# A change to a kernel

A Trainium2 kernel in raw Bass. Each change is traced through the code before it is run; then its result is given, and at the end why.

## The inputs

From the reference program:

~~~python
D_MODEL = 1024
BATCH = 1
SEQ = 512
DEPTH = 2
HEAD_DIM = 64
ROPE_DIM = HEAD_DIM // 4
ROPE_THETA = 500000.0
NORM_EPS = 1e-6
Q_BLOCK = 128
D_FF = 4 * D_MODEL
A_HEADS = 8
A_NOPE = HEAD_DIM - ROPE_DIM
A_KV_RANK = 256
IDX_HEADS = 8
IDX_DIM = 64
TOPK_MAX = 256
B_HEADS = 8
C_HEADS = 16
C_KV_GROUPS = 2
C_HPG = C_HEADS // C_KV_GROUPS
CMP_LEN = 32
CMP_STRIDE = 16
CMP_HIDDEN = 2 * HEAD_DIM
SEL_LEN = 64
SEL_N_MAX = 16
WINDOW = 512
N_BRANCH = 3
FORCE_SCORE = 1e4
AB_WIDTHS = (A_HEADS * HEAD_DIM, A_KV_RANK, ROPE_DIM, IDX_HEADS * IDX_DIM, IDX_DIM, IDX_HEADS,
             B_HEADS * HEAD_DIM, B_HEADS * HEAD_DIM, B_HEADS * HEAD_DIM, B_HEADS)
AB_IN = sum(AB_WIDTHS)
C_WIDTHS = (C_HEADS * HEAD_DIM,) + (C_KV_GROUPS * HEAD_DIM,) * 6 + (C_HEADS * N_BRANCH,)
C_IN = sum(C_WIDTHS)
MIX_WIDTH_AB = (A_HEADS + B_HEADS) * HEAD_DIM
MIX_WIDTH_C = C_HEADS * HEAD_DIM
N_EVEN = (DEPTH + 1) // 2
N_ODD = DEPTH // 2
DEPTH_2 = 1
CHUNK = 64
DA_HEADS = 4
DA_HEAD_DIM = 64
def setup_inputs(seed=0):
    out = dict(first_inputs(seed))
    for name, value in second_inputs(seed + 1).items():
        if name != "x":
            out[name + "_2"] = value
    return out
def setup_inputs(seed=0):
    import zlib
    import numpy as np
    out = dict(_drawn_inputs(seed))
    spreads = {}
    factors = {'a_kv_norm': 5.487,
     'a_kidx_norm': 2.954,
     'c_pe_k': 25.96,
     'c_pe_v': 5.017,
     'qn_g_2': 8.0,
     'kn_g_2': 5.425,
     'lam_q1_2': 5.761,
     'lam_k1_2': 5.164,
     'lam_q2_2': 10.753,
     'lam_k2_2': 2.804,
     'subln_g_2': 15.058,
     'sb_out_g_2': 13.511,
     'b_router_g_2': 21.704,
     'b_router_e_2': 23.264,
     'g_ffn_2': 5.74}
    for name, (base, spread) in spreads.items():
        noise = np.random.default_rng([zlib.crc32(name.encode()), seed]).standard_normal(out[name].shape)
        drawn = base * np.exp(spread * noise) if base else spread * noise
        out[name] = __import__('jax').numpy.asarray(drawn.astype(out[name].dtype))
    for name, factor in factors.items():
        out[name] = (out[name] * factor).astype(out[name].dtype)
    return out
~~~

## The kernel

This version passes the check below. Parts that the changes do not touch are left out, as marked.

~~~python
from contextlib import ExitStack
import numpy as np
import concourse.bass as bass
from concourse import mybir
from concourse.alu_op_type import AluOpType as ALU
F32 = mybir.dt.float32
I32 = mybir.dt.int32
U32 = mybir.dt.uint32
ACT = mybir.ActivationFunctionType
AX = mybir.AxisListType
P = 128
T = 512
# ... lines 13 to 15 left out
NB = T // P
D_FF = 4096
FT = D_FF // P
# ... lines 19 to 21 left out
RING = 6
HD = 64
SCALE = HD ** -0.5
ROPE = 16
# ... lines 26 to 35 left out
BUCKETS = 32
LV = 640
# ... lines 38 to 46 left out
CH_2 = CH_M1 + 2 * FT
CH_2O = CH_2 + N_2
N_CH = CH_2O + N_O
MLP = [("up", 0), ("up", 1), ("down", 0), ("up", 2), ("down", 1), ("up", 3), ("down", 2), ("down", 3)]
SCALED = {"ab": 0, "m0": N_AB, "c": N_AB + FT, "m1": N_AB + FT + N_C, "2": N_AB + 2 * FT + N_C, "end": N_AB + 2 * FT + N_C + N_2}
PAIRS = {"ab": 0, "abo": 4, "m0": 8, "h0": 12, "c": 28, "co": 32, "m1": 36, "h1": 40, "2": 56, "2o": 60}
def shape_constants():
# ... lines 54 to 74 left out
    inv = (f(500000.0) ** (-np.arange(0, ROPE, 2, dtype=f) / f(ROPE))).astype(f)
# ... lines 76 to 94 left out
    rel = np.arange(LV) - (T - 1)
# ... lines 96 to 110 left out
        self.at, w = {}, 0
# ... lines 112 to 128 left out
def lay_out(i):
# ... lines 130 to 133 left out
    aq, ckv, akr, aqi, aki, awi, bq, bk, bv, bf = np.cumsum([0, 512, 256, 16, 512, 64, 8, 512, 512, 512])
# ... lines 135 to 171 left out
    row = lambda v: np.broadcast_to(v.reshape(1, -1), (P, v.size))
# ... lines 173 to 188 left out
class Signals(dict):
    def __init__(self, nc, stack):
        self.nc, self.stack = nc, stack
    def new(self, *names):
        for n in names:
            self[n] = self.stack.enter_context(self.nc.semaphore(n))
class Chain:
    def __init__(self, sem):
        self.sem, self.n = sem, 0
    def link(self, ins):
        ins.then_inc(self.sem, 1)
        self.n += 1
        return self.n
class Channel:
    def __init__(self, bank, filled, emptied):
        self.bank, self.filled, self.emptied = bank, filled, emptied
        self.n, self.at = 0, {}
    def end(self, ins, name):
        ins.then_inc(self.filled, 1)
        self.n += 1
        self.at[name] = self.n
class Core:
    def __init__(self, nc, t, cpack, vpack, out, stack):
        self.nc, self.t, self.cpack, self.vpack, self.out, self.stack = nc, t, cpack, vpack, out, stack
        self.pe, self.act, self.dve, self.pool, self.sp = nc.tensor, nc.scalar, nc.vector, nc.gpsimd, nc.sync
# ... lines 214 to 223 left out
    def const(self, name):
        return self.cpack.view(self.consts, name)
    def vec(self, name):
        return self.vpack.view(self.vecs, name)
def signals(k):
    s = k.s
    s.new("x_in0", "x_in1", "x_in2", "x_in3", "vecs_in", "consts_in", "tables_in", *(f"ring_in{j}" for j in range(RING)))
    s.new("gains_in", "eps_ready", "u_ready", "h_ready", "prod_done", "first_out", "shared", "combined", "ws_ready", "us_ready", "scaled")
    s.new("sum_square_g", "sums_ready_g", "fin_log", "fin_sum")
    s.new("act_chain", "dve_chain", "square_ready", "square_used", "root_ready", "sum_square", "sums_ready")
    s.new("filled6", "emptied6", "filled7", "emptied7", "roped")
    s.new("wu_in", "ck_ready", "ki_normed", "gate_abs", "gate_log", "cum_ready", "cum_in")
    s.new("idx_done", "idx_read", "idx_added")
    s.new("lg_done", "masked", "exp_done", "t_done", "turned0", "turned1")
# ... lines 238 to 244 stand in the diff
    nc, sb = k.nc, k.sb
    k.x = sb("x", [P, KT, T])
    k.u = sb("u", [P, KT, T])
# ... lines 248 to 254 left out
    k.vecs = sb("vecs", [P, k.vpack.width])
    k.consts = sb("consts", [P, k.cpack.width])
    k.bank = [k.stack.enter_context(nc.psum_tensor(f"bank{b}", [P, T], F32)).ap() for b in range(8)]
# ... lines 258 to 263 stand in the diff
    k.m1 = [sb(f"first{q}", [P, HT], stack=k.dense) for q in range(2)]
    k.u3 = [sb(f"third{q}", [P, HT], stack=k.dense) for q in range(2)]
    k.us = {}
    with ExitStack() as st:
        soft_buffers(k, st)
        k.y = sb("y_ab", [P, N_AB + 1, T], stack=st)
        k.us["ab"] = quarters(k.eb, 3)
        k.us["abo"] = quarters(k.y[:, BK:BK + 6, :], 3)
        k.wuk = k.et
        k.wuv = k.on2
        k.vb = sb("v_fox", [P, NB, T], stack=st)
        k.vd = sb("v_dsa", [P, NB, T], stack=st)
# ... lines 276 to 281 stand in the diff
    with ExitStack() as st:
        k.um = sb("u_mlp", [P, KT, T], stack=st)
        um = sb("u_mlp_sums", [P, 6, T], stack=st)
# ... lines 285 to 289 left out
    with ExitStack() as st:
        exp_buffers(k, st)
        k.us["c"] = quarters(k.eb, 3)
# ... lines 293 to 296 left out
        k.gt = sb("gates", [P, NB, 48], stack=st)
# ... lines 298 to 308 left out
        k.ceT = [[flat(k.cw1[n][:, 16 * a:16 * a + 16, :]) for a in range(2)] for n in "kv"]
    with ExitStack() as st:
        soft_buffers(k, st)
        k.y2 = sb("y_2", [P, N_2, T], stack=st)
        k.nt = [sb(f"norm_root{b}", [P, T], stack=st) for b in range(2)]
        k.sg = sb("subln_s", [P, 1], stack=st)
        k.gq = sb("gq_s", [P, 1], stack=st)
# ... lines 316 to 322 stand in the diff
    k.yscr = nc.dram_tensor("y_pairs", [4 * T, D // 2], F32, kind="Internal").ap()
    k.scr = nc.dram_tensor("bias_scratch", [4, P * LV], F32, kind="Internal").ap()
def quarters(ap, n):
    return [ap[:, 2 * i:2 * i + 2, :].rearrange("p a (h t) -> p (a h) t", t=HT) for i in range(n)]
def exp_buffers(k, st):
    k.eb = k.sb("exps", [P, 6, T], stack=st)
    k.E = [k.eb[:, b, :] for b in range(6)]
# ... lines 330 to 334 left out
    k.on = [k.on2[:, b, :].rearrange("p (b d) -> p b d", d=P) for b in range(2)]
def program(nc, t, cpack, vpack, out):
    with ExitStack() as stack:
# ... lines 338 to 340 left out
        k.act_own, k.dve_own = Chain(k.s["act_chain"]), Chain(k.s["dve_chain"])
# ... lines 342 to 348 left out
AQ, AQI, BQ, BK, CKV, MI, MF, BV = 0, 4, 8, 12, 16, 18, 19, 20
KC, KS, KW, VC, VS, VW, GL = 8, 9, 10, 11, 12, 13, 14
DQ, DK, DV, SQ, SK, SV = 0, 4, 8, 12, 16, 20
ROPED = {n: i + 1 for i, n in enumerate(
# ... lines 353 to 356 left out
NSA = [(m, x, b) for m in range(8) for x in range(2) for b in range(NB)]
# ... lines 358 to 382 left out
    pe, s, ch = k.pe, k.s, k.ch7
# ... lines 384 to 395 left out
    pe, s, ch = k.pe, k.s, k.ch7
# ... lines 397 to 401 left out
    pe, s, ch = k.pe, k.s, k.ch6
# ... lines 403 to 408 left out
    at = {1: 0, 6: 2, 7: 4, 5: 6, 2: 1, 4: 3, 3: 5} if n in OPENING else {1: 0, 6: 1, 7: 2, 5: 3, 2: 4, 4: 5, 3: 6}
# ... lines 410 to 413 left out
def pe_block(k, c, tile, sums, at=None, order=(0, 1, 2, 3), mid=None):
# ... lines 415 to 423 left out
        for ch in k.channels:
            pe.wait_ge(ch.emptied, ch.n)
    pe.wait_ge(s[f"ring_in{c % RING}"], 16 * (c // RING + 1))
    pe.wait_ge(s[f"ring_in{(c + 1) % RING}"], 16 * ((c + 1) // RING + 1))
# ... lines 428 to 441 left out
        for bank, w, x in four:
# ... lines 443 to 461 left out
def pe_out(k, first, name, order=(0, 1, 2, 3)):
# ... lines 463 to 480 left out
def pe_turn(k, ch, name, tiles):
    pe = k.pe
    pe.wait_ge(ch.emptied, ch.n)
    for m, src in enumerate(tiles):
        ins = pe.transpose(ch.bank[:, m * P:(m + 1) * P], src, k.const("ident"))
    ch.end(ins, name)
def pe_ab_prepare(k):
# ... lines 488 to 490 left out
    pe.wait_ge(s["scaled"], SCALED["m0"])
# ... lines 492 to 504 left out
    for m in range(4):
        ch = k.channels[(m + 1) % 2]
# ... lines 507 to 509 left out
        ch.end(pe.matmul(ch.bank, k.const("sel_rope"), mi, start=False, stop=True), ("k_dsa", m))
    for b in range(NB):
        ch = k.channels[(b + 1) % 2]
# ... lines 513 to 515 left out
        ch.end(ins, ("v_dsa", b))
def pe_index(k):
# ... lines 518 to 521 left out
    for m in range(4):
        if m < 3:
            pe_rope(k, k.channels[m % 2], ("aqi", m + 1), k.y[:, AQI + m + 1, :])
        pe.wait_ge(s["roped"], ROPED["aqi", m])
        q = k.y[:, AQI + m, :]
# ... lines 527 to 534 left out
def pe_soft(k):
    pe, s = k.pe, k.s
    pe.wait_ge(s["idx_read"], 24)
    pe.wait_ge(s["cum_in"], 16 * 16)
    for step in range(len(SOFT) + 4):
# ... lines 540 to 553 stand in the diff
    if n >= 2:
        pe.wait_ge(s["masked"], 2 * (n - 1))
    if kind == "fox":
# ... lines 557 to 583 left out
    pe, s, ch = k.pe, k.s, k.ch6
# ... lines 585 to 594 left out
    pe, s, ch = k.pe, k.s, k.ch7
# ... lines 596 to 601 left out
def pe_c_prepare(k):
    pe, s, y = k.pe, k.s, k.yc
    pe.wait_ge(s["scaled"], SCALED["m1"])
# ... lines 605 to 610 left out
        ch = k.channels[x]
# ... lines 612 to 629 left out
    for step in range(len(NSA) + 5):
        if step < len(NSA):
            pe_nsa_logits(k, step)
        m, at = divmod(step, 8)
# ... lines 634 to 656 left out
def pe_nsa_turn(k, n):
    pe, s = k.pe, k.s
    m, x, b = NSA[n]
    for a in range(2):
        pe.wait_ge(s["c_scaled"], 2 * n + a + 1)
        if n:
            pe.wait_ge(s[f"c_turned{a}"], n)
# ... lines 664 to 666 left out
        ins.then_inc(s["c_t_done"], 1)
def pe_nsa_values(k, n):
    pe, s, ch = k.pe, k.s, k.ch6
    m, x, b = NSA[n]
    for a in range(2):
        pe.wait_ge(s[f"c_turned{a}"], n + 1)
# ... lines 673 to 677 left out
    if x == 1:
        ch.end(ins, ("nsa", m))
    else:
        ins.then_inc(s["c_weighed"], 1)
def pe_cmp_logits(k, m):
    pe, ch = k.pe, k.ch7
# ... lines 684 to 687 left out
    ch.end(ins, ("cmp", m))
def pe_cmp_turn(k, m):
    pe, s, ch = k.pe, k.s, k.ch7
# ... lines 691 to 695 left out
    ch.end(ins, ("cmpT", m))
# ... lines 697 to 703 left out
def pe_norm_tiles(k, name, kinds):
    pe, s = k.pe, k.s
    for i, kind in enumerate(kinds):
        n, ch = len(k.square_free), k.channels[i % 2]
        pe.wait_ge(s["square_ready"], n + 1)
        pe.wait_ge(ch.emptied, ch.n)
        ch.end(pe.matmul(ch.bank, k.const(kind), k.sqp[n % 2], start=True, stop=True), (name, i))
        k.square_free.append((ch.filled, ch.n))
# ... lines 712 to 728 stand in the diff
        if step < len(DA):
            pe_da_logits(k, step)
        if 0 <= step - 2 < len(DA):
# ... lines 732 to 736 left out
def pe_da_logits(k, n):
# ... lines 738 to 741 left out
    for a in range(2):
        r = slice(a * HD, (a + 1) * HD)
        pe.matmul(logits_bank(k, n, a)[:, 0:P * (b + 1)], k.y2[r, DQ + h, b * P:(b + 1) * P], k.y2[r, DK + h, 0:P * (b + 1)],
                  start=True, stop=True).then_inc(s["d_lg_done"], 1)
def pe_da_turn(k, n):
# ... lines 747 to 752 stand in the diff
    for j in range(b + 1):
        ins = pe.transpose(k.bank[4 + n % 2][:, j * P:(j + 1) * P], e[:, j * P:(j + 1) * P], k.const("ident"))
    ins.then_inc(s["d_t_done"], 1)
def pe_da_values(k, n):
    pe, s, ch = k.pe, k.s, k.ch6
# ... lines 758 to 760 left out
    for j in range(b + 1):
        ins = pe.matmul(ch.bank[:, 0:P], k.ET[n % 2][:, j * P:(j + 1) * P], k.vda[:, j, h * P:(h + 1) * P],
                        start=j == 0, stop=j == b)
    ch.end(ins, ("da", n))
def pe_da_store(k, n):
    pe, ch = k.pe, k.ch7
# ... lines 767 to 771 left out
    ch.end(ins, ("da_store", h))
PARTS = [(a, j, T - P * j) for a in range(2) for j in range(NB - 1, -1, -1)]
def pe_sb(k):
    pe, s, y = k.pe, k.s, k.y2
    for m in range(4):
        for i, (a, j, w) in enumerate(PARTS):
# ... lines 778 to 784 left out
        for i, (a, j, w) in enumerate(PARTS):
# ... lines 786 to 797 left out
        for a, ch in enumerate(k.channels):
# ... lines 799 to 814 left out
def scalar_program(k):
# ... lines 816 to 841 left out
    act_norm_tiles(k, "o2", [k.u[:, m, :] for m in range(KT)], [P] * 4 + [HD] * 4, "o_normed")
    act_sum(k, CH_2O, 5, k.um, "g_ffn")
def act_inputs(k, dst, gain, tiles):
    g = k.gfa if gain is None else k.vec(gain)
    for t in tiles:
        k.act.activation(dst[:, t, :], k.x[:, t, :], ACT.Copy, scale=g[:, t:t + 1]).then_inc(k.s["u_ready"], 1)
def act_square_sum(k, nth, i, t):
    act, s = k.act, k.s
    act.wait_ge(s["sums_ready"], 7 * nth + (max(1, i - 2) if i >= 2 else 0))
    act.activation(k.sqp[i % 2], k.x[:, t, :], ACT.Square).then_inc(s["sum_square"], 1)
def act_first(k, c, dst):
    act, s, n = k.act, k.s, c // 2
    act.wait_ge(s["prod_done"], 7 * n + 2)
    act.copy(dst, block_parts(k, n)[1]).then_inc(s["first_out"], 1)
def act_square(k, src):
# ... lines 857 to 859 left out
    act.activation(k.sqp[n % 2], src, ACT.Square).then_inc(k.s["square_ready"], 1)
    k.squares += 1
def act_root(k, name, ch, src, dst, n):
    act = k.act
    act.wait_ge(ch.filled, ch.at[name])
    act.activation(dst, src, ACT.Ln, bias=k.eps[0:dst.shape[0]], scale=1.0 / n).then_inc(ch.emptied, 1)
    act.wait_ge(ch.emptied, ch.at[name])
    act.activation(dst, dst, ACT.Exp, scale=-0.5).then_inc(k.s["root_ready"], 1)
    k.roots += 1
    k.root_at[name] = k.roots
def act_take(k, ch, name, dst, src):
    k.act.wait_ge(ch.filled, ch.at[name])
    k.act.copy(dst, src).then_inc(ch.emptied, 1)
def act_project(k, first, n, y, root):
    for j in range(0, n, 2):
# ... lines 875 to 880 stand in the diff
    act.wait_ge(ch.filled, ch.at["norm_fin"])
    act.activation(log, ch.bank, ACT.Ln, bias=k.eps, scale=1.0 / D).then_inc(ch.emptied, 1)
    act.wait_ge(ch.emptied, ch.at["norm_fin"])
    act.activation(mean, log, ACT.Exp, scale=-1.0).then_inc(s["fin_log"], 1)
    act.wait_ge(k.ch6.emptied, k.ch6.at["norm_a2"])
# ... lines 886 to 888 left out
    k.root_at["norm_a2"] = k.roots + 1
    act.activation(k.sums, log, ACT.Exp, scale=-0.5).then_inc(s["root_ready"], 1)
    k.root_at["norm_fin"] = k.roots = k.roots + 2
def act_sum(k, first, nth, dst, gain):
    act, s = k.act, k.s
    for i in range(N_O // 2):
        c = first + 2 * i
        n = c // 2
        act_first(k, c, k.m1[n % 2])
        for t, at in ((2 * i + 1, 1), (2 * i, 2)):
# ... lines 899 to 901 left out
        for a, t in enumerate((2 * i + 1, 2 * i)):
# ... lines 903 to 905 left out
def act_square_g(k, i, t):
# ... lines 907 to 909 left out
    act.activation(k.sqg[i % 2], k.x[:, t, :], ACT.Square, scale=k.vec("g_fin")[:, t:t + 1]).then_inc(s["sum_square_g"], 1)
def act_mlp(k, first, layer, root):
    act, s = k.act, k.s
    for i, (kind, q) in enumerate(MLP[:-1]):
        for j in range(0, KT, 2):
# ... lines 915 to 920 left out
            if kind == "up":
                for a in (1, 0):
                    act.wait_ge(s["scaled"], SCALED[f"m{layer}"] + KT * q + j + 2 - a)
                    act.activation(k.hs[q % 2][:, j + a, :], k.rc[a], ACT.Square).then_inc(s["h_ready"], 1)
def act_ab_prepare(k):
    act, s, y = k.act, k.s, k.y
    act.wait_ge(s["scaled"], SCALED["m0"])
# ... lines 928 to 936 left out
    for b in (0, 2):
        act_take(k, k.ch7, ("v_fox", b), k.vb[:, b, :], k.ch7.bank)
    act_take(k, k.ch7, "ki", y[:, BV, :], k.ch7.bank)
    for m in (0, 2):
        act_take(k, k.ch7, ("k_dsa", m), k.kd[:, m, :], k.ch7.bank)
    for b in (0, 2):
        act_take(k, k.ch7, ("v_dsa", b), k.vd[:, b, :], k.ch7.bank)
# ... lines 944 to 957 left out
def sized_tile(k, n, b, a):
    at = P * (10 * a + b * (b + 1) // 2)
    return k.eb.rearrange("p b t -> p (b t)")[:, at:at + P * (b + 1)]
# ... lines 961 to 963 left out
def act_exps(k, n, b, masked, done, tile=wide_tile):
    act, s = k.act, k.s
    neg, total, inv = soft_columns(k, n)
    for a in range(2):
        e = tile(k, n, b, a)
        act.wait_ge(s[masked], 2 * n + a + 1)
        act.activation(e, e, ACT.Exp, bias=neg[:, a:a + 1], scale=-1.0, accum_out=total[:, a:a + 1]).then_inc(s[done], 1)
# ... lines 971 to 976 stand in the diff
        if 0 <= n < len(SOFT):
            w = P * (SOFT[n][2] + 1)
            if n:
# ... lines 980 to 985 stand in the diff
            act_take(k, k.ch7, ("store", kind, m), k.u[:, m + (4 if kind == "fox" else 0), :], k.ch7.bank)
def act_c_prepare(k):
    act, s, y = k.act, k.s, k.yc
    wins = y[:, VC, :].rearrange("p (n l) -> p l n", l=CMP_STRIDE)
    act.wait_ge(s["scaled"], SCALED["m1"])
    act.wait_ge(s["win_zero"], 2)
    for a in range(2):
        r = slice(a * HD, (a + 1) * HD)
        act.copy(k.xg["v"][r, 0:16, a, 0:N_CMP], wins[r, :, 0:N_CMP])
        act.copy(k.xg["v"][r, 16:32, a, 0:N_CMP], wins[r, :, 1:N_CMP + 1])
        ins = act.copy(k.xg["v"][r, :, a, N_CMP:32], k.vec("pe_v")[r].unsqueeze(2))
    ins.then_inc(s["win_v"], 1)
    act.wait_ge(k.ch6.emptied, k.ch6.at["gates"])
    act.activation(k.gt, k.gt, ACT.Exp, scale=-1.0).then_inc(s["gates_exp"], 1)
    act.wait_ge(s["win_v"], 1)
    for x, ch in ((0, k.ch7), (1, k.ch6)):
        act_take(k, ch, f"tokens{x}", k.vcs[x].rearrange("p j d -> p (j d)"), ch.bank)
    act.wait_ge(s["hid_z"], 1)
    act.activation(k.hz, k.hz, ACT.Exp, scale=-2.0 * float(np.sqrt(2.0 / np.pi))).then_inc(s["hid_exp"], 1)
def act_nsa(k):
# ... lines 1006 to 1019 stand in the diff
        if 0 <= n < len(NSA) and n % 8 == 7:
            act_take(k, k.ch6, ("nsa", n // 8), k.u[:, n // 8, :], k.ch6.bank)
def nsa_weights_free(k, eng, n):
    m, x, b = NSA[n]
    if b == 0 and m and x == 0:
        eng.wait_ge(k.s["c_weighed"], m)
    if b == 0 and m and x == 1:
        eng.wait_ge(k.ch6.filled, k.ch6.at["nsa", m - 1])
def act_nsa_turned(k, n):
# ... lines 1029 to 1049 stand in the diff
        act.wait_ge(k.ch7.emptied, k.ch7.at["sb_store", 3])
    for i in range(len(tiles) + 1):
        if i < len(tiles):
            act_square(k, tiles[i])
        if i:
            if i >= 3:
                act.wait_ge(s[used], i - 2)
            act_root(k, (name, i - 1), k.channels[(i - 1) % 2], k.channels[(i - 1) % 2].bank, k.nt[(i - 1) % 2], sizes[i - 1])
def act_da(k):
    act, s = k.act, k.s
    for step in range(len(DA) + 4):
# ... lines 1061 to 1063 left out
        if 0 <= n < len(DA) and n % 2 == 0:
            w = P * (DA[n][1] + 1)
            if n >= 2:
                act.wait_ge(k.ch6.filled, k.ch6.at["da", n - 2])
            act.wait_ge(s["d_t_done"], n + 1)
            act.copy(k.ET[0][:, 0:w], k.bank[4][:, 0:w]).then_inc(s["d_turned0"], 1)
        n = step - 4
        if 0 <= n < len(DA) and DA[n][1] == NB - 1:
            act_take(k, k.ch7, ("da_store", DA[n][0]), k.u[:, DA[n][0], :], k.ch7.bank)
# ... lines 1073 to 1095 left out
def vector_program(k):
# ... lines 1097 to 1100 left out
    dve.tensor_tensor(k.gfa, k.vec("g_fin"), k.vec("g_a2"), ALU.mult).then_inc(s["eps_ready"], 1)
# ... lines 1102 to 1108 left out
    dve.wait_ge(s["vecs_in"], 16)
    dve.wait_ge(s["tables_in"], 16)
# ... lines 1111 to 1128 left out
def dve_weights(k, c):
# ... lines 1130 to 1137 left out
    dve.wait_ge(s[f"ring_in{c % RING}"], 16 * (c // RING + 1))
    dve.wait_ge(s[f"ring_in{(c + 1) % RING}"], 16 * ((c + 1) // RING + 1))
# ... lines 1140 to 1178 left out
def dve_outputs(k, c, first, second, mid=None):
    dve, s, own, n = k.dve, k.s, k.dve_own, c // 2
    part, u2, u3 = block_parts(k, n), k.m1[n % 2], k.u3[n % 2]
    dve_shared(k, c, first[:, 0:HT])
    own.link(dve.tensor_tensor(first[:, HT:T], u2, part[5], ALU.add))
# ... lines 1184 to 1188 left out
    k.first_at = own.link(dve.tensor_tensor(first[:, 0:HT], first[:, 0:HT], part[2], ALU.add))
    dve.tensor_tensor(second[:, 0:HT], u3, part[4], ALU.add).then_inc(s["combined"], 1)
def dve_last_output(k, c, first):
    dve, s, n = k.dve, k.s, c // 2
    dve.wait_ge(k.dve_own.sem, k.first_at)
    dve.wait_ge(s["prod_done"], 7 * n + 7)
    dve.tensor_tensor(first[:, HT:T], first[:, HT:T], block_parts(k, n)[3], ALU.add).then_inc(s["combined"], 1)
def dve_take(k, ch, name, dst, src):
    k.dve.wait_ge(ch.filled, ch.at[name])
    k.dve.tensor_copy(dst, src).then_inc(ch.emptied, 1)
def dve_project(k, first, n, y, name):
    dve, s = k.dve, k.s
    for j in range(0, n, 2):
        c = first + j
        dve_weights(k, c + 2)
        dve_outputs(k, c, y[:, j, :], y[:, j + 1, :], (lambda: dve_fin_mean(k)) if name == "norm_a2" and j == 0 else None)
        dve.wait_ge(s["root_ready"], k.root_at[name])
        dve.wait_ge(s["combined"], 2 * (c // 2) + 1)
        dve.tensor_tensor(y[:, j + 1, :], y[:, j + 1, :], k.rs, ALU.mult).then_inc(s["scaled"], 1)
        dve_last_output(k, c, y[:, j, :])
        dve.wait_ge(s["combined"], 2 * (c // 2) + 2)
# ... lines 1210 to 1215 stand in the diff
    dve.wait_ge(s["fin_log"], 1)
    dve.wait_ge(ch.filled, ch.at["norm_a2"])
    dve.tensor_tensor(mean, mean, ch.bank, ALU.mult).then_inc(ch.emptied, 1)
    dve.wait_ge(s["fin_log"], 2)
    dve.tensor_tensor(mean, mean, log, ALU.add).then_inc(s["fin_sum"], 1)
def dve_fin(k):
    dve = k.dve
    for t in range(KT):
        k.dve_own.link(dve.scalar_tensor_tensor(k.x[:, t, :], k.x[:, t, :], k.vec("g_fin")[:, t:t + 1], k.sums, ALU.mult, ALU.mult))
def dve_add(k, c, j):
    dve, s, own, n = k.dve, k.s, k.dve_own, c // 2
    part, u2, u3 = block_parts(k, n), k.m1[n % 2], k.u3[n % 2]
    first, second = k.x[:, j, :], k.x[:, j + 1, :]
    top, bottom = slice(0, HT), slice(HT, T)
    dve.wait_ge(s["first_out"], n + 1)
    dve.wait_ge(own.sem, own.link(dve.tensor_tensor(first[:, top], first[:, top], u2, ALU.add)))
    dve_shared(k, c, u2)
    a = own.link(dve.tensor_tensor(first[:, bottom], first[:, bottom], u2, ALU.add))
# ... lines 1234 to 1237 left out
    own.link(dve.tensor_tensor(first[:, bottom], first[:, bottom], part[5], ALU.add))
# ... lines 1239 to 1242 left out
    own.link(dve.tensor_tensor(first[:, top], first[:, top], part[2], ALU.add))
# ... lines 1244 to 1246 left out
    dve.tensor_tensor(first[:, bottom], first[:, bottom], part[3], ALU.add).then_inc(s["combined"], 1)
# ... lines 1248 to 1263 left out
def dve_mlp(k, first, layer, name):
    dve, s = k.dve, k.s
    behind = None
    for i, (kind, q) in enumerate(MLP[:-1]):
        for j in range(0, KT, 2):
# ... lines 1269 to 1275 left out
            if kind == "up":
# ... lines 1277 to 1280 left out
                dve.scalar_tensor_tensor(k.rc[1], k.rc[1], 0.0, k.rs, ALU.max, ALU.mult).then_inc(s["scaled"], 1)
                dve_last_output(k, c, k.rc[0])
                dve.wait_ge(s["combined"], 2 * (c // 2) + 2)
                dve.scalar_tensor_tensor(k.rc[0], k.rc[0], 0.0, k.rs, ALU.max, ALU.mult).then_inc(s["scaled"], 1)
# ... lines 1285 to 1287 left out
def dve_rope(k, ch, name, src):
    dve, own = k.dve, k.dve_own
# ... lines 1290 to 1292 left out
    dve.wait_ge(ch.filled, ch.at["rope", name])
# ... lines 1294 to 1297 left out
def dve_ab_prepare(k):
    dve, s, y, own = k.dve, k.s, k.y, k.dve_own
    z, a, c = k.gz
    dve.wait_ge(s["scaled"], SCALED["m0"])
    dve.wait_ge(own.sem, own.link(dve.tensor_scalar(z, y[0:8, MF, :], k.vec("b_f")[0:8], None, ALU.add)))
    dve.scalar_tensor_tensor(a, z, -1.0, z, ALU.mult, ALU.min).then_inc(s["gate_abs"], 1)
    dve.wait_ge(k.ch6.filled, k.ch6.at["w_idx"])
# ... lines 1305 to 1312 left out
    dve.scalar_tensor_tensor(mi[0:HD], mi[0:HD], k.vec("g_ki")[0:HD], k.sums[0:HD], ALU.mult, ALU.mult).then_inc(s["ki_normed"], 1)
# ... lines 1314 to 1320 left out
    dve.wait_ge(own.sem, own.link(dve.tensor_tensor_scan(c, k.const("ones")[0:8, 0:1].to_broadcast([8, T]), a, 0.0, ALU.mult, ALU.add)))
# ... lines 1322 to 1355 left out
def dve_masks(k, n, b, mask, done, read, free, scale, tile=wide_tile):
    dve, s, w = k.dve, k.s, P * (b + 1)
    neg, total, inv = soft_columns(k, n)
# ... lines 1359 to 1365 left out
    dve, own = k.dve, k.dve_own
# ... lines 1367 to 1371 left out
        at[b] = own.link(dve.match_replace(scores, top, scores, TAKEN))
    else:
        at[b] = own.link(dve.max(top, scores))
def dve_soft(k):
    dve, s, own = k.dve, k.s, k.dve_own
    top_at, tops = {}, 0
    dve.wait_ge(s["idx_added"], 24)
    for step in range(len(SOFT) + 4):
# ... lines 1380 to 1390 left out
        m, at = divmod(step, 4)
# ... lines 1392 to 1401 left out
        for j, at in ((2, 22), (3, 23), (0, 29), (1, len(SOFT) + 3)):
# ... lines 1403 to 1408 left out
def dve_soft_turned(k, n):
    dve, s = k.dve, k.s
    if 0 <= n < len(SOFT):
        w = P * (SOFT[n][2] + 1)
        neg, total, inv = soft_columns(k, n)
        if n:
            dve.wait_ge(k.ch6.filled, k.ch6.at["soft", n - 1])
# ... lines 1416 to 1418 left out
def dve_soft_out(k, n):
    dve, s, own = k.dve, k.s, k.dve_own
    if 0 <= n < len(SOFT):
        kind, m, b = SOFT[n]
        neg, total, inv = soft_columns(k, n)
        by_head = lambda v: v.rearrange("p (a d) -> p a d", a=2)
        pair = n // NB
        if b == 0 and pair >= 2:
            kind2, m2, b2 = SOFT[NB * (pair - 2)]
            dve.wait_ge(k.ch7.filled, k.ch7.at["store", kind2, m2])
        dve.wait_ge(own.sem, k.inv_at)
        dve.wait_ge(k.ch6.filled, k.ch6.at["soft", n])
        dve.tensor_tensor(by_head(k.on[m % 2][:, b, :]), by_head(k.ch6.bank[:, 0:P]),
                          inv.unsqueeze(2).to_broadcast([P, 2, HD]), ALU.mult).then_inc(k.ch6.emptied, 1)
def dve_c_prepare(k):
    dve, s, y, own = k.dve, k.s, k.yc, k.dve_own
    dve.wait_ge(s["scaled"], SCALED["m1"])
    g = k.gt
    dve.wait_ge(k.ch6.filled, k.ch6.at["gates"])
    dve.tensor_tensor(g, k.ch6.bank.rearrange("p (b f) -> p b f", f=P)[:, :, 0:48],
                      k.vec("b_gate").unsqueeze(1).to_broadcast([P, NB, 48]), ALU.add).then_inc(k.ch6.emptied, 1)
# ... lines 1440 to 1459 left out
    dve_take(k, k.ch6, ("hid", "k"), flat(k.hid[:, 0:2, :]), k.ch6.bank[:, 0:64])
# ... lines 1461 to 1463 left out
    dve.wait_ge(own.sem, own.link(dve.tensor_tensor(hid[:, :, 0:N_CMP], hid[:, :, 0:N_CMP],
                                                    hid[:, :, N_CMP:32].to_broadcast([P, 4, N_CMP]), ALU.add)))
# ... lines 1466 to 1476 left out
    dve.wait_ge(k.ch6.filled, k.ch6.at["k_cmp"])
    dve.tensor_copy(k.kc[0:HD, 0, :], k.ch6.bank[0:HD, 0:32])
    dve.tensor_copy(k.kc[HD:P, 1, :], k.ch6.bank[HD:P, 0:32]).then_inc(k.ch6.emptied, 1)
    dve.wait_ge(k.ch7.filled, k.ch7.at["v_cmp"])
# ... lines 1481 to 1483 left out
def dve_nsa(k):
    dve, s = k.dve, k.s
    for step in range(len(NSA) + 5):
        m, at = divmod(step, 8)
        if step < len(NSA):
            free = (s["c_t_done"], 2 * (step - 4) + 1, 1) if step >= 4 else None
            dve_masks(k, step, NSA[step][2], causal(k, NSA[step][2]), "c_lg_done", "c_masked", free, SCALE, sized_tile)
        if m < 8 and at == 0:
# ... lines 1492 to 1499 stand in the diff
            dve_rope(k, k.ch7, ("cq", m + 1), k.yc[:, m + 1, :])
        if step >= 16 and (step - 16) % 16 == 6:
# ... lines 1502 to 1506 left out
def dve_nsa_scale(k, n):
    dve, s, own = k.dve, k.s, k.dve_own
    m, x, b = NSA[n]
# ... lines 1510 to 1526 stand in the diff
def dve_cmp_logits(k, m):
    dve, s, own, pc = k.dve, k.s, k.dve_own, k.pc
    mx, sm = cmp_columns(k, m)
    dve.wait_ge(k.ch7.filled, k.ch7.at["cmp", m])
# ... lines 1531 to 1534 left out
    dve.tensor_tensor(pc, pc, mx.unsqueeze(2).to_broadcast([P, 8, 32]), ALU.subtract).then_inc(s["cmp_shifted"], 1)
def dve_cmp_weights(k, m):
    dve, s, own, pc = k.dve, k.s, k.dve_own, k.pc
# ... lines 1538 to 1545 left out
    dve.wait_ge(own.sem, own.link(dve.tensor_tensor(by_head(sm), by_head(sm), k.gt[:, :, 6 * m:6 * m + 4:3], ALU.mult)))
    dve.tensor_tensor(pc, pc, sm.unsqueeze(2).to_broadcast([P, 8, 32]), ALU.mult).then_inc(s["cmp_weights"], 1)
def dve_2_prepare(k):
    dve, s, y, own = k.dve, k.s, k.y2, k.dve_own
    dve.wait_ge(s["scaled"], SCALED["end"])
    lam, lt = k.small[:, 400:404], k.ET[0][:, 0:P]
    lv = k.vec("lam").rearrange("p (s x) -> p s x", s=2)
    dve.wait_ge(own.sem, own.link(dve.tensor_tensor(lt, lv[:, 0, :], lv[:, 1, :], ALU.mult)))
# ... lines 1554 to 1574 stand in the diff
def dve_da(k):
    dve, s = k.dve, k.s
    dve.wait_ge(k.dve_own.sem, k.lam_at)
    for step in range(len(DA) + 4):
        if step < len(DA):
            h, b = DA[step]
            free = (s["d_t_done"], step - 2, 0) if step >= 3 else None
            dve_masks(k, step, b, k.bf[:, h, T - P * (b + 1):T], "d_lg_done", "d_masked", free, 1.0)
# ... lines 1583 to 1585 left out
        if 0 <= n < len(DA) and n % 2:
            w = P * (DA[n][1] + 1)
            if n >= 2:
                dve.wait_ge(k.ch6.filled, k.ch6.at["da", n - 2])
# ... lines 1590 to 1592 left out
        if 0 <= n < len(DA):
            h, b = DA[n]
            if b == 0 and h >= 2:
                dve.wait_ge(k.ch7.filled, k.ch7.at["da_store", h - 2])
            dve_take(k, k.ch6, ("da", n), k.on[h % 2][:, b, :], k.ch6.bank[:, 0:P])
def dve_da_mix(k, n):
    dve, s, own = k.dve, k.s, k.dve_own
    h, b = DA[n]
    w = P * (b + 1)
    neg, total, inv = soft_columns(k, n)
    e0, e1 = k.E[(2 * n) % 6][:, 0:w], k.E[(2 * n + 1) % 6][:, 0:w]
    dve.wait_ge(s["d_exp_done"], 2 * n + 2)
    dve.wait_ge(own.sem, own.link(dve.reciprocal(inv, total)))
    dve.wait_ge(own.sem, own.link(dve.tensor_tensor(inv[:, 1:2], inv[:, 1:2], k.small[:, 403:404], ALU.mult)))
    dve.wait_ge(own.sem, own.link(dve.tensor_scalar(e1, e1, inv[:, 1:2], None, ALU.mult)))
    dve.scalar_tensor_tensor(e0, e0, inv[:, 0:1], e1, ALU.mult, ALU.subtract).then_inc(s["d_mixed"], 1)
def dve_sb(k):
    dve, s, own = k.dve, k.s, k.dve_own
# ... lines 1611 to 1626 left out
        for a, ch in enumerate(k.channels):
# ... lines 1628 to 1632 left out
    sp = sp_tile(k, a, j)[:, 0:w]
# ... lines 1634 to 1642 left out
def sync_program(k):
    sp, s, t = k.sp, k.s, k.t
    gains = slice(0, k.vpack.at["b_gate"][0])
    sp.dma_start(k.vecs[:, gains], t["vecs"][:, gains]).then_inc(s["gains_in"], 16)
    for c in range(N_CH):
        if c >= RING:
            free = c - RING
# ... lines 1650 to 1653 left out
        if c == 4:
            first = slice(0, k.cpack.at["rope_c"][0])
            sp.dma_start(k.consts[:, first], t["consts"][:, first]).then_inc(s["consts_in"], 16)
        sp.dma_start(k.ring[c % RING], weights_of(k, c)).then_inc(s[f"ring_in{c % RING}"], 16)
        if c == RING - 1:
            others = slice(k.vpack.at["b_gate"][0], k.vpack.width)
            sp.dma_start(k.vecs[:, others], t["vecs"][:, others]).then_inc(s["vecs_in"], 16)
            rest = slice(k.cpack.at["rope_c"][0], k.cpack.width)
            sp.dma_start(k.consts[:, rest], t["consts"][:, rest]).then_inc(s["tables_in"], 16)
            sp.dma_start(k.wuk, t["w_uk"]).then_inc(s["wu_in"], 16)
            sp.dma_start(k.wuv, t["w_uv"]).then_inc(s["wu_in"], 16)
        if c == CH_ABO + RING - 1:
            sp.wait_ge(s["cum_ready"], 1)
            for h in range(8):
# ... lines 1668 to 1673 stand in the diff
            for n in "vk":
# ... lines 1675 to 1686 stand in the diff
def moe_buffers(k):
    s = k.s
    k.dense.close()
    s.new("router_in", *(f"w_in{j}" for j in range(SLOTS) if j >= len(W_IN) and not 0 <= j - SLOTS + LATE < RING))
    s.new("routed", "route_shifted", "route_exp")
    s.new("h_turned", "h_copied0", "h_copied1", "h_stored", "x_turned", "x_copied0", "x_copied1")
    s.new("counted_in", "counted", "count_ready")
    s.new("w_used", "slots_ready", "meta_done", "idx_ready", "gathered", "g_turned", "g_copied")
    s.new("sig_exp", "sig_log", "sig_ready", "taken", "both", "hid_done", "hid_turned", "hidT_done", "o_done", *(f"scattered{j}" for j in range(SETS)))
    s.new(*(f"pairs_in{b}" for b in range(NB)), "paired", "last_turned", "last_ready", "last_done", "last_out", "out_added", "out_done")
# ... lines 1697 to 1756 left out
    landed, before = piece_in(k, g % SLOTS)
# ... lines 1758 to 1760 left out
    landed, before = piece_in(k, g % SLOTS)
    k.pe.wait_ge(landed, before + 16 * (g // SLOTS + 1))
def moe_sync(k):
    sp, s = k.sp, k.s
# ... lines 1765 to 1801 left out
    before = k.hN[:, 0:n_b + NE]
# ... lines 1803 to 1818 left out
    pe, s, ch = k.pe, k.s, k.ch7
# ... lines 1820 to 1928 left out
def moe_scalar(k):
# ... lines 1930 to 1947 left out
    for e in range(NE + 1):
# ... lines 1949 to 1959 left out
        if e:
            act.wait_ge(s["hid_turned"], e)
            act.copy(k.hT.rearrange("p c a t -> p (c a t)"), k.bank[4][:, 0:2 * P]).then_inc(s["hidT_done"], 1)
# ... lines 1963 to 1968 left out
def act_tokens(k, blocks):
    act, s = k.act, k.s
    for b in blocks:
        for h in range(2):
            act.wait_ge(s["x_turned"], 2 * b + h + 1)
            act.copy(k.xtok[:, b, h * T:(h + 1) * T], k.bank[TOKEN_BANKS[b % 2][h]]).then_inc(s[f"x_copied{h}"], 1)
def up_used(e):
    return TURN[e, 3] + 1
def act_gathered(k, e):
    k.act.wait_ge(k.s["g_turned"], e + 1)
    k.act.copy(k.xT[e % 2].rearrange("p c a t -> p (c a t)"), k.bank[0]).then_inc(k.s["g_copied"], 1)
# ... lines 1980 to 1996 left out
    dve, s, own, j = k.dve, k.s, k.dve_own, e % (2 * SETS)
# ... lines 1998 to 2059 left out
def dve_first_of_equals(k, onehot, values, best, tmp, mr, n):
    dve, own = k.dve, k.dve_own
    bc = lambda v: v.unsqueeze(2).to_broadcast([P, NB, n])
    dve.wait_ge(own.sem, own.link(dve.tensor_tensor(tmp, values, bc(best), ALU.is_equal)))
    dve.wait_ge(own.sem, own.link(dve.tensor_tensor(tmp, tmp, k.const("rev8")[:, 0:n].unsqueeze(1).to_broadcast([P, NB, n]), ALU.mult)))
    dve.wait_ge(own.sem, own.link(dve.tensor_reduce(mr, tmp, AX.X, ALU.max)))
    dve.wait_ge(own.sem, own.link(dve.tensor_tensor(onehot, tmp, bc(mr), ALU.is_equal)))
def dve_route(k):
    dve, s, own = k.dve, k.s, k.dve_own
# ... lines 2069 to 2079 left out
    before = k.hN[:, 0:(NB + 1) * NE].rearrange("p (b e) -> p b e", e=NE)
# ... lines 2081 to 2086 left out
    for b in range(NB):
        scaled = own.link(dve.scalar_tensor_tensor(k.lg[:, b, :], k.bank[b][:, 0:n], k.rtok[:, 4 * b:4 * b + 1], k.vec("b_router"),
                                                   ALU.mult, ALU.add))
    dve.wait_ge(own.sem, scaled)
# ... lines 2091 to 2133 left out
    dve, own, n_b = k.dve, k.dve_own, NB * NE
# ... lines 2135 to 2137 left out
def moe_pool(k):
    pool, s = k.pool, k.s
    pool.wait_ge(s["zeroed"], 64)
# ... lines 2141 to 2159 left out
def fallback(k, e, c):
    pe, act, dve, sp, s = k.pe, k.act, k.dve, k.sp, k.s
    own, done, half = Chain(s["f_dve"]), Chain(s["f_pe"]), EH // 2
# ... lines 2163 to 2190 left out
    act.copy(xT.rearrange("p c a t -> p (c a t)"), k.bank[0]).then_inc(s["f_act"], 1)
# ... lines 2192 to 2207 left out
    act.copy(k.hT.rearrange("p c a t -> p (c a t)"), k.bank[4][:, 0:2 * P]).then_inc(s["f_act"], 1)
# ... lines 2209 to 2213 left out
    act.activation(o, k.bank[5], ACT.Copy, scale=mt[:, 2:3]).then_inc(s["f_act"], 1)
# ... lines 2215 to 2226 left out
    sp, act, s = k.sp, k.act, k.s
# ... lines 2228 to 2245 left out
~~~

## The check

Each version is built for the chip and then run in the instruction-level simulator with its race detector on. The run must end, and the outputs must be finite and agree with the reference within bounds. A version can fail by a data race, a semaphore race, a deadlock, NaN or inf, wrong values, a read of memory that it has not written, or a refusal by the build. The simulator fills memory that was never written with NaN and refuses most reads of bytes that still belong to an earlier tile. The race detector takes semaphore waits and drains, with what follows from them, as order. Queue order serves between TensorE's matmuls and transposes, except in the row-tile case below; on another engine it does not order a compute instruction's write after an earlier compute instruction's read, whatever the distance. It also counts as data races, when nothing orders them, two engines on one PSUM bank and 32-partition quadrant, reads included; two matmuls from different row tiles of one tiling mode into one bank and quadrant; and two Pool instructions in which different Q7 cores both read or both write the same 16 partitions, the cores being counted from each operand's start partition. A wait on an engine's compute instruction covers its earlier compute instructions. Most reads of SBUF or PSUM bytes last written under another tensor's name are refused, padding included.

## Change 1, to the kernel above

~~~diff
--- before.py
+++ after.py
@@ -238,7 +238,7 @@
     s.new("c_lg_done", "c_masked", "c_exp_done", "c_scaled", "c_t_done", "c_turned0", "c_turned1", "c_weighed")
     s.new("gates_exp", "cmp_k_in", "cmp_v_in", "cmp_2_in", "win_zero")
     s.new("win_v", "win_k", "hid_z", "hid_exp", "hid_ready", "cmp_shifted", "cmp_exp", "cmp_weights")
-    s.new("zeroed", "row_out", "bias_in", "lam_dot", "lam_exp", "qk_normed")
+    s.new("zeroed", "row_out", "bias_in", "lam_dot", "lam_exp", "qk_normed", "qk_square", "filled4", "emptied4", "filled5", "emptied5")
     s.new("d_lg_done", "d_masked", "d_exp_done", "d_mixed", "d_t_done", "d_turned0", "d_turned1")
     s.new("z_done", "z_read", "z_abs", "z_log", "sp_ready", "later_done", "z_less", "a_ready", "o_normed")
 def buffers(k):
@@ -258,6 +258,7 @@
     k.ch6 = Channel(k.bank[6], k.s["filled6"], k.s["emptied6"])
     k.ch7 = Channel(k.bank[7], k.s["filled7"], k.s["emptied7"])
     k.channels = [k.ch6, k.ch7]
+    k.turns = [Channel(k.bank[b], k.s[f"filled{b}"], k.s[f"emptied{b}"]) for b in (4, 5)]
     k.dense = k.stack.enter_context(ExitStack())
     k.ring = [sb(f"ring{j}", [P, KT, P], stack=k.dense) for j in range(RING)]
     k.ws = [[sb(f"w_sum{q}{i}", [P, KT // 2, P], stack=k.dense) for i in range(3)] for q in range(2)]
@@ -276,6 +277,7 @@
         k.kd = sb("k_dsa", [P, NB, T], stack=st)
         k.add = k.y[:, BV + 2:BV + 5, :]
         k.wsc = sb("w_idx", [P, NB, 8], stack=st)
+        k.row = [k.y[:, AQI:AQI + 4, :].rearrange("p b t -> p (b t)")[:, LV * (h % 3):LV * (h % 3 + 1)] for h in range(4)]
         k.gz = [ap.rearrange("p k m -> p (k m)")[0:8] for ap in k.ws[1]]
         k.frs = k.y[:, CKV:CKV + 4, :]
         k.fls = k.y[:, BV + 1, :]
@@ -316,7 +318,7 @@
         k.vda = sb("v_da", [P, NB, T], stack=st)
         k.vsb = sb("v_sb", [P, NB, T], stack=st)
         k.bf = sb("bias", [P, 4, T], stack=st)
-        k.row = [k.eb.rearrange("p b t -> p (b t)")[:, LV * h:LV * (h + 1)] for h in range(4)]
+        k.qsq = [v[:, m, :] for v in (k.vda, k.vsb) for m in range(4)]
         k.us["2"] = quarters(k.eb, 3)
         k.us["2o"] = (quarters(k.vsb, 2) + quarters(k.bf, 2))[0:3]
     k.hscr = nc.dram_tensor("h_tokens", [2 * T, D // 2], F32, kind="Internal").ap()
@@ -540,14 +542,26 @@
         if step < len(SOFT):
             pe_soft_logits(k, step)
         m, at = divmod(step, 4)
+        if 1 <= m <= 4 and at == 0:
+            pe_row(k, m - 1, 1)
         if m < 4 and at == 1:
             pe_rope(k, k.ch7, ("aq", m), k.y[:, AQ + m, :])
         if 0 <= step - 2 < len(SOFT):
             pe_soft_turn(k, step - 2)
         if 0 <= step - 3 < len(SOFT):
             pe_soft_values(k, step - 3)
+        if m < 4 and at == 3:
+            pe_row(k, m, 0)
         if 0 <= step - 4 < len(SOFT) and SOFT[step - 4][2] == NB - 1:
             pe_store(k, step - 4)
+def pe_row(k, h, q):
+    pe, s, ch = k.pe, k.s, k.ch7
+    w = T if q == 0 else LV - T
+    pe.wait_ge(s["tables_in"], 16)
+    pe.wait_ge(s["vecs_in"], 16)
+    pe.wait_ge(ch.emptied, ch.n)
+    ch.end(pe.matmul(ch.bank[:, 0:w], k.vec("rel")[0:BUCKETS, h * P:(h + 1) * P],
+                     k.const("buckets")[0:BUCKETS, q * T:q * T + w], start=True, stop=True), ("row", h, q))
 def pe_soft_logits(k, n):
     pe, s = k.pe, k.s
     kind, m, b = SOFT[n]
@@ -712,17 +726,15 @@
 def pe_2_prepare(k):
     pe, s, y = k.pe, k.s, k.y2
     pe.wait_ge(s["scaled"], SCALED["end"])
-    pe.wait_ge(s["tables_in"], 16)
-    for h in range(4):
-        for q, ch in enumerate(k.channels):
-            w = T if q == 0 else LV - T
-            pe.wait_ge(ch.emptied, ch.n)
-            ch.end(pe.matmul(ch.bank[:, 0:w], k.vec("rel")[0:BUCKETS, h * P:(h + 1) * P],
-                             k.const("buckets")[0:BUCKETS, q * T:q * T + w], start=True, stop=True), ("row", h, q))
-    for i, (name, first) in enumerate((("v_da", DV), ("v_sb", SV))):
-        for b in range(NB):
-            pe_turn(k, k.channels[b % 2], (name, b), [y[:, first + m, b * P:(b + 1) * P] for m in range(4)])
-    pe_norm_tiles(k, "qk", ["pair_ones"] * 8)
+    for i in range(8):
+        ch = k.channels[i % 2]
+        pe.wait_ge(s["qk_square"], i + 1)
+        pe.wait_ge(ch.emptied, ch.n)
+        ch.end(pe.matmul(ch.bank, k.const("pair_ones"), k.qsq[i], start=True, stop=True), ("qk", i))
+        if i >= 4:
+            pe_turn(k, k.turns[i % 2], ("v_da", i - 4), [y[:, DV + m, (i - 4) * P:(i - 3) * P] for m in range(4)])
+    for b in range(NB):
+        pe_turn(k, k.turns[b % 2], ("v_sb", b), [y[:, SV + m, b * P:(b + 1) * P] for m in range(4)])
     pe.wait_ge(s["qk_normed"], 8)
 def pe_da(k):
     for step in range(len(DA) + 4):
@@ -747,6 +759,8 @@
     pe, s = k.pe, k.s
     h, b = DA[n]
     pe.wait_ge(s["d_mixed"], n + 1)
+    if n < 2:
+        pe.wait_ge(k.turns[n].emptied, k.turns[n].n)
     if n >= 2:
         pe.wait_ge(s[f"d_turned{n % 2}"], n // 2)
     e = k.E[(2 * n) % 6]
@@ -875,6 +889,10 @@
         act_first(k, first + j, y[:, j, 0:HT])
         if j == 0:
             root()
+        if first == CH_2 and 2 <= j <= 8:
+            k.act.wait_ge(k.s["scaled"], SCALED["2"] + j)
+            for t in (j - 2, j - 1):
+                k.act.activation(k.qsq[t], y[:, t, :], ACT.Square).then_inc(k.s["qk_square"], 1)
 def act_fin_roots(k):
     act, s, ch = k.act, k.s, k.ch7
     log, mean = k.rt
@@ -971,6 +989,7 @@
 def act_soft(k):
     act, s = k.act, k.s
     for step in range(len(SOFT) + 4):
+        m, at = divmod(step, 4)
         if step < len(SOFT):
             act_exps(k, step, SOFT[step][2], "masked", "exp_done")
         n = step - 2
@@ -980,6 +999,12 @@
                 act.wait_ge(k.ch6.filled, k.ch6.at["soft", n - 1])
             act.wait_ge(s["t_done"], 2 * n + 1)
             act.copy(k.ET[0][:, 0:w], k.bank[4][:, 0:w]).then_inc(s["turned0"], 1)
+        if 1 <= m <= 4 and at == 0:
+            act_take(k, k.ch7, ("row", m - 1, 1), k.row[m - 1][:, T:LV], k.ch7.bank[:, 0:LV - T])
+        if m < 4 and at == 3:
+            if m == 3:
+                act.wait_ge(s["row_out"], 16)
+            act_take(k, k.ch7, ("row", m, 0), k.row[m][:, 0:T], k.ch7.bank)
         n = step - 4
         if 0 <= n < len(SOFT) and SOFT[n][2] == NB - 1:
             kind, m, b = SOFT[n]
@@ -1006,14 +1031,14 @@
     act, s = k.act, k.s
     for step in range(len(NSA) + 5):
         m, at = divmod(step, 8)
+        n = step - 3
+        if 0 <= n < len(NSA):
+            act_nsa_turned(k, n)
         if step < len(NSA):
             act_exps(k, step, NSA[step][2], "c_masked", "c_exp_done", sized_tile)
         if m < 8 and at == 0:
             act.wait_ge(s["cmp_shifted"], m + 1)
             act.activation(k.pc, k.pc, ACT.Exp).then_inc(s["cmp_exp"], 1)
-        n = step - 3
-        if 0 <= n < len(NSA):
-            act_nsa_turned(k, n)
         if m < 8 and at == 4:
             act_take(k, k.ch7, ("cmpT", m), k.pcT.rearrange("p h q -> p (h q)"), k.ch7.bank[:, 0:2 * P])
         n = step - 4
@@ -1029,21 +1054,21 @@
     act, s = k.act, k.s
     m, x, b = NSA[n]
     nsa_weights_free(k, act, n)
-    act.wait_ge(s["c_t_done"], 2 * n + 1)
-    act.copy(k.ceT[x][0][:, 0:b + 1, b * P:(b + 1) * P],
-             k.bank[4][:, 0:P * (b + 1)].rearrange("p (j t) -> p j t", t=P)).then_inc(s["c_turned0"], 1)
+    for a in range(2):
+        act.wait_ge(s["c_t_done"], 2 * n + a + 1)
+        act.copy(k.ceT[x][a][:, 0:b + 1, b * P:(b + 1) * P],
+                 k.bank[4 + a][:, 0:P * (b + 1)].rearrange("p (j t) -> p j t", t=P)).then_inc(s[f"c_turned{a}"], 1)
 def act_2_prepare(k):
     act, s, y = k.act, k.s, k.y2
-    for h in range(4):
-        act_take(k, k.ch6, ("row", h, 0), k.row[h][:, 0:T], k.ch6.bank)
-        act_take(k, k.ch7, ("row", h, 1), k.row[h][:, T:LV], k.ch7.bank[:, 0:LV - T])
     act.wait_ge(s["scaled"], SCALED["end"])
     act.wait_ge(s["lam_dot"], 1)
     act.activation(k.small[:, 400:402], k.small[:, 400:402], ACT.Exp).then_inc(s["lam_exp"], 1)
-    for name, v in (("v_da", k.vda), ("v_sb", k.vsb)):
-        for b in (0, 2):
-            act_take(k, k.ch6, (name, b), v[:, b, :], k.ch6.bank)
-    act_norm_tiles(k, "qk", [y[:, DQ + m, :] for m in range(8)], [HD] * 8, "qk_normed")
+    for i in range(8):
+        if i >= 2:
+            act.wait_ge(s["qk_normed"], i - 1)
+        act_root(k, ("qk", i), k.channels[i % 2], k.channels[i % 2].bank, k.nt[i % 2], HD)
+    for b in range(NB):
+        act_take(k, k.turns[b % 2], ("v_sb", b), k.vsb[:, b, :], k.turns[b % 2].bank)
 def act_norm_tiles(k, name, tiles, sizes, used):
     act, s = k.act, k.s
     if name == "o2":
@@ -1210,6 +1235,9 @@
         dve.tensor_tensor(y[:, j, :], y[:, j, :], k.rs, ALU.mult).then_inc(s["scaled"], 1)
         if name == "norm_a2" and j == 6:
             dve_fin(k)
+        if name == "norm_a2" and j == 10:
+            dve.wait_ge(s["bias_in"], 64)
+            k.bias_at = k.dve_own.link(dve.tensor_tensor(k.bf, k.bf, k.const("chunked").unsqueeze(1).to_broadcast([P, 4, T]), ALU.add))
 def dve_fin_mean(k):
     dve, s, ch = k.dve, k.s, k.ch6
     log, mean = k.rt
@@ -1492,8 +1520,6 @@
             dve_cmp_logits(k, m)
         if 0 <= step - 2 < len(NSA):
             dve_nsa_scale(k, step - 2)
-        if 0 <= step - 3 < len(NSA):
-            dve_nsa_turned(k, step - 3)
         if m < 8 and at == 2:
             dve_cmp_weights(k, m)
         if m < 7 and at == 5:
@@ -1510,17 +1536,9 @@
     neg, total, inv = soft_columns(k, n)
     dve.wait_ge(s["c_exp_done"], 2 * n + 2)
     dve.wait_ge(own.sem, own.link(dve.reciprocal(inv, total)))
-    dve.wait_ge(own.sem, own.link(dve.tensor_tensor(inv, inv, k.gt[:, b, 6 * m + 1 + x:6 * m + 6:3], ALU.mult)))
     for a in range(2):
-        e = sized_tile(k, n, b, a)
-        dve.tensor_scalar(e, e, inv[:, a:a + 1], None, ALU.mult).then_inc(s["c_scaled"], 1)
-def dve_nsa_turned(k, n):
-    dve, s = k.dve, k.s
-    m, x, b = NSA[n]
-    nsa_weights_free(k, dve, n)
-    dve.wait_ge(s["c_t_done"], 2 * n + 2)
-    dve.tensor_copy(k.ceT[x][1][:, 0:b + 1, b * P:(b + 1) * P],
-                    k.bank[5][:, 0:P * (b + 1)].rearrange("p (j t) -> p j t", t=P)).then_inc(s["c_turned1"], 1)
+        e, q = sized_tile(k, n, b, a), 6 * m + 3 * a + 1 + x
+        dve.tensor_scalar(e, e, inv[:, a:a + 1], k.gt[:, b, q:q + 1], ALU.mult, ALU.mult).then_inc(s["c_scaled"], 1)
 def cmp_columns(k, m):
     q = 300 + 20 * (m % 2)
     return k.small[:, q:q + 8], k.small[:, q + 10:q + 18]
@@ -1554,21 +1572,19 @@
     dve.tensor_reduce(lam[:, 0:2], lt.rearrange("p (s x) -> p s x", s=2), AX.X, ALU.add).then_inc(s["lam_dot"], 1)
     own.link(dve.tensor_scalar(k.sg, k.vec("subln"), 1.0 - LAMBDA_INIT, None, ALU.mult))
     gains = own.link(dve.tensor_scalar(k.gq, k.vec("g_qn"), SCALE, None, ALU.mult))
-    for name, v in (("v_da", k.vda), ("v_sb", k.vsb)):
-        for b in (1, 3):
-            dve_take(k, k.ch7, (name, b), v[:, b, :], k.ch7.bank)
     dve.wait_ge(s["lam_exp"], 1)
     dve.wait_ge(own.sem, own.link(dve.tensor_tensor(lam[:, 2:3], lam[:, 0:1], lam[:, 1:2], ALU.subtract)))
     k.lam_at = own.link(dve.tensor_scalar(lam[:, 3:4], lam[:, 2:3], LAMBDA_INIT, None, ALU.add))
     dve.wait_ge(own.sem, gains)
     dve_norm_tiles(k, "qk", [y[:, DQ + m, :] for m in range(8)], [k.gq] * 4 + [k.vec("g_kn")] * 4, "qk_normed")
-    dve.wait_ge(s["bias_in"], 64)
-    dve.wait_ge(own.sem, own.link(dve.tensor_tensor(k.bf, k.bf, k.const("chunked").unsqueeze(1).to_broadcast([P, 4, T]), ALU.add)))
+    dve.wait_ge(own.sem, k.bias_at)
 def dve_norm_tiles(k, name, tiles, gains, done):
     dve, s = k.dve, k.s
     for i, src in enumerate(tiles):
         dve.wait_ge(s["root_ready"], k.root_at[name, i])
         dve.scalar_tensor_tensor(src, src, gains[i][:, 0:1], k.nt[i % 2], ALU.mult, ALU.mult).then_inc(s[done], 1)
+        if name == "qk" and i >= 4:
+            dve_take(k, k.turns[i % 2], ("v_da", i - 4), k.vda[:, i - 4, :], k.turns[i % 2].bank)
         if name == "o2" and i % 2:
             dve.wait_ge(s[done], i + 1)
             dve_input_sums(k, lambda t: k.u[:, t, :], k.us["2o"], i // 2)
@@ -1668,6 +1684,12 @@
                 m, a = divmod(h, 2)
                 sp.dma_start(k.frs[HD * a + m:HD * a + m + 1, m, :], k.gz[1][h:h + 1]).then_inc(s["cum_in"], 16)
                 sp.dma_start(k.fls[HD * a + 32 + m:HD * a + 33 + m], k.gz[0][h:h + 1]).then_inc(s["cum_in"], 16)
+            for h in range(4):
+                sp.wait_ge(k.ch7.emptied, k.ch7.at["row", h, 1])
+                sp.dma_start(k.scr[h].rearrange("(p c) -> p c", c=LV), k.row[h]).then_inc(s["row_out"], 16)
+                if h == 0:
+                    sp.wait_ge(s["row_out"], 16)
+            sp.wait_ge(s["row_out"], 64)
             for q in range(4):
                 sp.dma_start(k.yscr.rearrange("(q p c) d -> q p (c d)", q=4, p=P)[q], t["zeros"]).then_inc(s["zeroed"], 16)
         if c == CH_C + RING:
@@ -1675,12 +1697,7 @@
                 sp.dma_start(k.cw1[n], t[f"cmp_{n}1"]).then_inc(s[f"cmp_{n}_in"], 16)
             sp.dma_start(k.ck2, t["cmp_k2"]).then_inc(s["cmp_2_in"], 16)
             sp.dma_start(k.cv2, t["cmp_v2"]).then_inc(s["cmp_2_in"], 16)
-        if c == CH_2O + RING - 1:
-            for h in range(4):
-                sp.wait_ge(k.ch7.emptied, k.ch7.at["row", h, 1])
-                sp.wait_ge(k.ch6.emptied, k.ch6.at["row", h, 0])
-                sp.dma_start(k.scr[h].rearrange("(p c) -> p c", c=LV), k.row[h]).then_inc(s["row_out"], 16)
-            sp.wait_ge(s["row_out"], 64)
+        if c == CH_2 + RING:
             for h in range(4):
                 src = k.scr[h, P - 1:P - 1 + P * (LV - 1)].rearrange("(p c) -> p c", c=LV - 1)[:, 0:T]
                 sp.dma_start(k.bf[:, h, :], src).then_inc(s["bias_in"], 16)
~~~

### Trace

1. Hunks in order.
- Semaphores: `qk_square`, `filled4/5`, `emptied4/5`.
- `k.turns`: channels over banks 4 and 5.
- `k.row` moves from `eb` to `y[:, AQI:AQI+4]`, three slots of 640.
- `k.qsq`: tiles of `vda` and `vsb`.
- `pe_soft`/`pe_row`: bias rows on ch7 in the soft phase.
- `pe_2_prepare`: row matmuls removed, squares from `qsq`, turns on banks 4/5.
- `pe_da_turn`: waits on `turns`.
- `act_project`: squares of q/k tiles.
- `act_soft`: takes rows.
- `act_nsa`: turning moved ahead of exps, both halves on ACT.
- `act_2_prepare`: roots, then v_sb takes.
- `dve_project`: bias add at j = 10.
- `dve_nsa_scale`: two pointer scalars; DVE turning removed.
- `dve_2_prepare`/`dve_norm_tiles`: v_da takes.
- Sync: row stores move to the ABO point, bias loads to `CH_2 + RING`.

2. Semaphores. The printed names come to roughly 100 in `signals` and some fifty later. Five more fit.

3. Row slots. 4·512 = 2048 floats and 3·640 = 1920, so the view is in bounds. Is AQI (tiles 4 to 7) still read by anything? `abo` sums use tiles 12 to 17, `frs` 16 to 19, `fls` 21 and `add` 22 to 24, none of them in AQI. The index queries are read by PE in `pe_index`, ahead of `pe_row` on PE. ACT waits for the row on `ch7.filled`, which covers PE's earlier reads. No overlap remains in the printed lines.

4. ch7 order in soft. PE: step 1 rope aq0, step 3 row(0,0), step 4 row(0,1), step 5 rope aq1, step 7 row(1,0) then store(3), step 8 row(1,1). ACT: step 3 row(0,0), step 4 row(0,1), step 7 row(1,0) then the store take. The orders match, and every PE write waits `ch.emptied, ch.n`, so fills are serial and no count has two meanings.
Can it deadlock? At step 4 PE's row(0,1) needs ACT's step-3 take. That follows exps(3) (masked 3, from logits 3) and turned(1) (turn(1), values(0)), all issued by PE in step 3 ahead of the row or earlier. ACT's step 4 needs turn(2) and values(1), which PE issues in step 4 after row(0,1), whose own wait is already met. Rope aq1 at step 5 then gets its emptied. At step 7 the store waits for row(1,0); ACT reaches that take after turn(5) and values(4), which PE issues before the row. No cycle is printed.

5. Step 15, `act.wait_ge(s["row_out"], 16)`: row 3 reuses slot 0. SP waits for `("row", 0, 1)`, met at step 4, stores row 0, and waits 16 before it issues row 1. Only row 0's increments can meet ACT's wait. SP then waits through row 3 at step 16; meanwhile the ring holds chunks up to `CH_ABO+5`, and the `cum_in` DMAs that `pe_soft` needs were issued ahead of the loop. The final 64 covers all four stores. No hang.

6. Are the row reads finished before the next scope reuses `y_ab`? `CH_ABO+6` is loaded only after `row_out` 64, and DVE's `dve_weights(c + 2)` waits for it from the third pair on. Their offsets lie inside the 28 KiB of `u_mlp` and `u_mlp_sums`. `y_ab` follows the soft buffers, which hold `eb` 12 KiB, `et` (aliased to `w_uk`, 256 by 512, 4 KiB) and `on2` 4 KiB. AQI thus starts at 20 + 8 = 28 KiB or more, past those bytes. Later buffers such as `hs` are written in the MLP, after the loads. It closes, given that scopes stack in declaration order.

7. `pe_row` operands: `rel` and `buckets` both at partitions 0 to 31, widths 512 and 128 in one bank; `vecs_in` and `tables_in` are waited for. Legal.

8. Squares. ACT at j = 2, 4, 6, 8 waits `SCALED["2"] + j`; each pair adds two, so pairs up to j−2 are complete, giving t = 0 to 7: exactly DQ and DK. DVE's scaling of pair j−2 needs `first_out` and the root, both already issued by ACT. No cycle. `vda` and `vsb` lie over MLP bytes; ACT has waited on CH_2's products, after the PE reads of the MLP operands.

9. Bias. The loads follow the ring load of `CH_2+6`, whose free wait is partly left out but concerns chunk CH_2. SP itself waited `row_out` 64, so the DRAM scratch is complete. DVE waits `bias_in` 64 at j = 10, and nothing those loads need comes later. `bias_at` is set there and waited on at the end of `dve_2_prepare`.

10. `pe_2_prepare`. Banks 4/5 held products; `SCALED["end"]` follows their DVE reads, and DVE waited for ACT's. For i = 4..7 PE multiplies `qsq[i]`, then turns v_da 0..3 on turns 0,1,0,1. Turn 2 at i = 6 waits for DVE's take 0, done after norm 4, which needs root 4; root 4 needs matmul 4 and `qk_normed` 3. This advances. v_da b overwrites `qsq[b]`, whose matmul came before the turn's fill. v_sb turns come after matmul 7, so `vsb` overwriting `qsq[4..7]` is ordered too.

11. Does `pe.wait_ge(s["qk_normed"], 8)` cover v_da 3, taken after norm 7? It does not. But `pe_da_turn` waits `turns[0]` and `turns[1]` at full count 4 for n = 0 and 1, and turns 1 carries v_da 3 and v_sb 3. values(0) uses only block 0, covered by turns 0; later values follow both waits.

12. `act_root` in the new loop: nt[i%2] is rewritten after `qk_normed` i−1, that is norm i−2. Keys `("qk", i)` agree. `square_free` and `k.squares` both lose eight entries, so indices and parity of o2's squares hold; ACT's waits in between follow PE's reads of `sqp`.

13. NSA. Turned(s−3) now stands before exps(s). It needs PE's turn(s−3), hence DVE's scale(s−3) at DVE step s−1, hence exps(s−3) and masks up to s−1. None needs exps(s). Some of the PE step lines are left out, but the cmp items they feed depend on ACT's earlier steps.
The gate index: the old slice gave 6m+1+x and 6m+4+x; the new `6m+3a+1+x` gives the same. Two pointer scalars of one dtype are permitted by the Trainium skill's VectorE page.

14. Removing `dve_nsa_turned` drops DVE's wait on `c_t_done` 2n+2. Is a tile or `inv` rewritten too early? `sized_tile` repeats every four n, and `dve_masks` keeps its free wait for turn(step−4), which also orders the scale reads of that n. `inv` is then safe for any rotation of two or more. `c_turned1` is now incremented by ACT with the same count n+1, and both halves keep `nsa_weights_free`.

15. Weighing. No fault followed from a step. The riskiest access is `vda`/`vsb` doubling as the squares and then the values: closed by the turn fill following each matmul and by `pe.wait_ge(k.turns[n].emptied, k.turns[n].n)`. The remainder of risk is in left-out lines: the DVE rope's step and the reuse of AQI bytes. The forecast is a pass.

Verdict before the run: it passes the check (chance of passing: 77 in 100).

### Result

The version passed the check. It also gave the right result on a Trainium2 chip.

## Why change 1 passed

A near version failed with a semaphore race:

~~~text
SemaphoreRace: Activation (I-6662) waits for semaphore $178 row_out >= 16, which can be met by SP (I-14789) (incremented it to 16) and also by SP (I-14793) (incremented it to 48): on hardware the wait may pass after either.
~~~

From that version to this one:

~~~diff
--- before.py
+++ after.py
@@ -1688,4 +1688,6 @@
                 sp.wait_ge(k.ch7.emptied, k.ch7.at["row", h, 1])
                 sp.dma_start(k.scr[h].rearrange("(p c) -> p c", c=LV), k.row[h]).then_inc(s["row_out"], 16)
+                if h == 0:
+                    sp.wait_ge(s["row_out"], 16)
             sp.wait_ge(s["row_out"], 64)
             for q in range(4):
~~~

The easiest place to break is the bias rows' three slots: `LV * (h % 3)` puts row 3 into row 0's slot. ACT therefore waits `act.wait_ge(s["row_out"], 16)` before it copies `("row", 3, 0)`, meaning "store of row 0 has read its bytes".

All four stores increment the same `row_out` by 16. By then ACT has taken rows 0, 1 and 2, so SP may have three stores outstanding. In the near version SP waited only for `ch7.emptied` between them, not for a store to finish, and the message says the wait can be met by I-14789 (to 16) and also by I-14793 (to 48), likely the stores of row 0 and row 2.

The added `if h == 0: sp.wait_ge(s["row_out"], 16)` makes row 0's store land before row 1's is issued. Row 3's store cannot interfere, since it needs ACT's later takes. So 16 has one meaning, and the final 64 asks for all four.

The rule that a wait must not be meetable by an increment ordered neither after the wait nor after the increments it counts comes from the check and the message. The Trainium skill's DMA page gives the hardware ground: DMAs complete in no fixed order, and two in flight on one semaphore can fill the count early. Without the wait, row 3 could then overwrite row 0 while it is being stored (not run on a chip).

The trace in hindsight. Step 5 decided it: it quoted the ACT wait, saw that row 3 reuses slot 0, and closed it with SP's wait before row 1's store, "Only row 0's increments can meet ACT's wait". The near version's message confirms that reading. The last step named `vda`/`vsb` as the riskiest access instead; that closure also stands, but the near run shows the row stores as the fragile place.

Step 4 left the DVE rope's place open, step 6 rested on unprinted soft-buffer sizes and on scopes stacking in declaration order, and step 14 left the rotation of `inv` unseen. The pass settles these for the check; the right result on the chip is one run in agreement. Step 9 closed the DRAM side and the semaphore but did not ask who last used the bytes under `bf`; the pass settles that for the simulator.

To carry over. When several DMAs share a semaphore and a buffer slot is reused on an intermediate count, check that the next DMA on that semaphore is issued only after the DMA meant by that count has been waited for, or only after the wait on that count.
